# A change to a kernel

A Trainium2 kernel in raw Bass. Each change is traced through the code before it is run; then its result is given, and at the end why.

## The inputs

From the reference program:

~~~python
D_MODEL = 1024
BATCH = 1
SEQ = 1024
DEPTH = 1
DEC_BATCH = 8
DEC_SEQ = 1
PAST_LEN = 8192
PAGE_SIZE = 128
POOL_WIDTH = D_MODEL // 2
POOL_WINDOWS = (2, 4, 8, 16)
N_POOL_GROUPS = len(POOL_WINDOWS)
POOL_GROUP_DIM = POOL_WIDTH // N_POOL_GROUPS
POOL_STATE_LEN = max(POOL_WINDOWS) - 1
N_HEADS = 8
QK_NOPE_DIM = 64
QK_ROPE_DIM = 32
QK_HEAD_DIM = QK_NOPE_DIM + QK_ROPE_DIM
V_HEAD_DIM = 64
MLA_WIDTH = N_HEADS * V_HEAD_DIM
Q_LORA_RANK = 384
KV_LORA_RANK = 256
MIX_WIDTH = POOL_WIDTH + MLA_WIDTH
IN_WIDTH = POOL_WIDTH + Q_LORA_RANK + KV_LORA_RANK + QK_ROPE_DIM
D_FF = 2816
CONV_WIDTH = 3
CONV_STATE_LEN = CONV_WIDTH - 1
ROPE_BASE = 10000.0
RMS_EPS = 1e-6
Q_BLOCK = 128
kernel_name = "hymba_pool_mla_convffn_step"
~~~

The reference program's inputs, by name, type and shape:

~~~text
x_prompt: float32 [1, 1024, 1024]
x_sample: float32 [8, 1, 1024]
cache_ckv: float32 [1, 640, 128, 256]
cache_kpe: float32 [1, 640, 128, 32]
state_pool: float32 [1, 8, 15, 512]
state_conv: float32 [1, 8, 2, 2816]
page_table: int32 [8, 64]
g_mix: float32 [1, 1024]
w_in: float32 [1, 1024, 1184]
g_q_a: float32 [1, 384]
w_uq: float32 [1, 384, 768]
g_qn: float32 [1, 80]
g_kv_a: float32 [1, 256]
w_uk: float32 [1, 256, 8, 64]
g_kn: float32 [1, 80]
w_uv: float32 [1, 256, 8, 64]
w_pool: float32 [1, 4, 128, 128]
s_pool: float32 [1, 512]
g_out: float32 [1, 1024]
w_o: float32 [1, 1024, 1024]
g_ffn: float32 [1, 1024]
w_gate: float32 [1, 1024, 2816]
w_up: float32 [1, 1024, 2816]
conv_w: float32 [1, 3, 2816]
conv_b: float32 [1, 2816]
w_down: float32 [1, 2816, 1024]
~~~

## The kernel

This version passes the check below. Parts that the changes do not touch are left out, as marked.

~~~python
from contextlib import ExitStack
import numpy as np
import concourse.bass as bass
from concourse import mybir
F32 = mybir.dt.float32
F32R = mybir.dt.float32r
I32 = mybir.dt.int32
ALU = mybir.AluOpType
ACT = mybir.ActivationFunctionType
AX = mybir.AxisListType
P = 128
D = 1024
DC = D // P
SEQ = 1024
# ... lines 15 to 17 left out
TOK = SEQ + NB
NT = SEQ // P + 1
PT = NT - 1
# ... lines 21 to 23 left out
NH, DN, DR, DV = 8, 64, 32, 64
# ... lines 25 to 30 left out
FF = 2816
FC = FF // P
# ... lines 33 to 58 left out
    def sem(self, name):
        return SEMAPHORES.alloc(self.nc, f"{self.tag}_{name}")
POST = [(0, 1, 0) for _ in range(NT)]
class Steps:
    def __init__(self, eng, sem, base=None):
        self.eng, self.sem, self.n, self.base = eng, sem, 0, base
# ... lines 65 to 74 left out
def newton_rsqrt(dve, step, out, mean, guess, tmp):
    step(dve.tensor_tensor(tmp, guess, guess, ALU.mult))
    step(dve.tensor_tensor(tmp, tmp, mean, ALU.mult))
    step(dve.tensor_scalar(tmp, tmp, -0.5, 1.5, ALU.mult, ALU.add))
    return dve.tensor_tensor(out, tmp, guess, ALU.mult)
def project_in(nc, io, keep):
# ... lines 81 to 83 left out
    with ExitStack() as stack:
# ... lines 85 to 137 left out
        def _(sp):
# ... lines 139 to 163 left out
            for n, i in enumerate(ORDER):
                if n >= 2 and n + 2 < NT:
                    load_x(n + 2)
                rows = P if i < PT else NB
# ... lines 168 to 170 left out
                sp.dma_start(dst("ckv", RK), ckv_nat[0:rows, n % 2, :]).then_inc(stored_kv[n % 2], 16)
# ... lines 172 to 180 left out
                sp.dma_start(dst("kpe", DR), keep.kpe[0:rows, i, :]).then_inc(stored_pe, 16)
# ... lines 182 to 188 left out
        def _(act):
# ... lines 190 to 219 left out
            def kept(n):
                i = ORDER[n]
                cols = slice(i * P, (i + 1) * P)
# ... lines 223 to 232 left out
                nc.scalar.activation(keep.cqT[:, :, cols], tr[:, bq, 0:RQ].rearrange("p (g t) -> p g t", t=P),
                                     ACT.Copy).then_inc(q_kept, 1)
                act.wait_ge(kv_turned, n + 1)
                nc.scalar.activation(keep.ckvT[:, :, cols], tr[:, bk, 0:RK].rearrange("p (g t) -> p g t", t=P),
# ... lines 237 to 333 left out
        def _(dve):
# ... lines 335 to 338 left out
            def norm_x(n):
                at = slice(n, n + 1)
                dve.wait_ge(gx_done, n + 1)
                step(nc.vector.tensor_scalar(tx[:, at], ssx[:, at], 1.0 / D, EPS, ALU.mult, ALU.add))
# ... lines 343 to 353 left out
            def latents(n):
                b = n % 2
                dve.wait_ge(u_out, n + 1)
                step(nc.vector.tensor_scalar(tl[:, n, 0:1], ssl[:, n, 0:1], 1.0 / RQ, EPS, ALU.mult, ALU.add))
                step(nc.vector.tensor_scalar(tl[:, n, 1:2], ssl[:, n, 1:2], 1.0 / RK, EPS, ALU.mult, ALU.add))
# ... lines 359 to 398 left out
        def _(pool):
# ... lines 400 to 408 left out
            def rotate(n):
# ... lines 410 to 418 left out
                nc.gpsimd.tensor_tensor(keep.kpe[:, i, HR:DR], rot[:, 2, :], rot[:, 3, :], ALU.add).then_inc(roped, 1)
# ... lines 420 to 434 left out
def make_heads(nc, io, keep):
    with ExitStack() as stack:
# ... lines 437 to 464 left out
        T = c.ps("T", [P, 2, 512])
# ... lines 466 to 494 left out
        def _(pe):
            def project(i):
                cols = slice(i * P, (i + 1) * P)
# ... lines 498 to 500 left out
                for k in range(2):
                    nc.tensor.matmul(K[:, i % 2, :], keep.ckvT[:, k, cols], w_uk[:, k, :],
# ... lines 503 to 505 left out
                for k in range(RQ // P):
                    for g in range(2):
                        last = nc.tensor.matmul(Q[:, i % 2, g, 0:4 * DH], keep.cqT[:, k, cols],
                                                w_uq[:, k, g * 4 * DH:(g + 1) * 4 * DH], start=(k == 0), stop=(k == 2))
                last.then_inc(projected, 1)
            def bank(n):
                if n >= 2:
                    pe.wait_ge(unit_out, n - 1)
                return T[:, n % 2, :]
            def turn(i):
                cols = slice(i * P, (i + 1) * P)
                for u in range(5):
# ... lines 518 to 520 left out
                    if u == 0:
                        for k in range(2):
                            last = nc.tensor.matmul(t[:, :], keep.ckvT[:, k, cols], w_uv[:, k, :],
# ... lines 524 to 558 left out
        def _(act):
# ... lines 560 to 581 left out
            def keep_units(i, us):
                for u in us:
# ... lines 584 to 587 left out
                    t = T[:, n % 2, :]
                    heads = t[0:DH, :].rearrange("p (h t) -> p h t", t=P)
                    hs = slice(4 * ((u - 1) % 2), 4 * ((u - 1) % 2) + 4)
                    cols = slice(i * P, (i + 1) * P) if i < PT else slice(SEQ, TOK)
# ... lines 592 to 594 left out
                    elif u < 3:
                        nc.scalar.activation(keep.kT[:, hs, cols], heads[:, :, 0:m], ACT.Copy).then_inc(unit_out, 1)
                    else:
                        if i == 0 and u == 3:
                            act.wait_ge(gains, 1)
                        dst = keep.qT[:, hs, cols] if i < PT else keep.q_new[:, hs, :]
# ... lines 601 to 609 left out
            def keep_pooled(g, j):
# ... lines 611 to 614 left out
                nc.scalar.activation(keep.mixT[:, g, j * F3:(j + 1) * F3], T[:, n % 2, 0:F3], ACT.Copy,
# ... lines 616 to 623 left out
        def _(dve):
            step = Steps(dve, dve_step)
            dve.wait_ge(consts, 16 * NCONST)
            nc.vector.tensor_scalar(keep.index[:], keep.pages[:], float(PAGE // 8), keep.sub_row[:], ALU.mult, ALU.add)
# ... lines 628 to 632 left out
            def sums(i):
                dve.wait_ge(squared, i + 1)
                step(nc.vector.tensor_reduce(ss[:, 0, :], sq_q[:].rearrange("p (h d) -> p h d", d=DH), AX.X, ALU.add))
                step(nc.vector.tensor_reduce(ss[:, 1, :], sq_k[:].rearrange("p (h d) -> p h d", d=DN), AX.X, ALU.add))
                step(nc.vector.tensor_scalar(ss[:, 1, :], ss[:, 1, :], kpe_ss[:, i:i + 1], None, ALU.add))
                nc.vector.tensor_scalar(mean[:], ss[:].rearrange("p a h -> p (a h)"), 1.0 / DH, EPS,
                                        ALU.mult, ALU.add).then_inc(summed, 1)
# ... lines 640 to 657 left out
            def sample_windows():
                dve.wait_ge(state_kept, 1)
                for g, w in enumerate(WINDOWS):
                    last = nc.vector.tensor_reduce(s_sum[:, g, :], keep.usT[:, g, :, HIST + 1 - w:HIST + 1], AX.X, ALU.add)
# ... lines 662 to 679 left out
            step(nc.vector.tensor_reduce(keep.s_own[:], prod, AX.X, ALU.add))
        @block.gpsimd
        def _(pool):
            step = Steps(pool, pool_step)
            pool.wait_ge(consts, 16 * NCONST)
            def rotate(i):
# ... lines 686 to 694 left out
                nc.gpsimd.tensor_tensor(b_, rot[:, 2], rot[:, 3], ALU.add).then_inc(rotated, 1)
                pool.wait_ge(rotated, i + 1)
            def window(g):
                src = keep.uT[:, g, :]
                for j in range(g + 1):
                    w, dst = 1 << j, run[:, j % 2, :]
                    done = 2 * w - 1
                    step(nc.gpsimd.tensor_tensor(dst[:, done:], src[:, done:], src[:, done - w:HIST + SEQ - w], ALU.add))
# ... lines 703 to 713 left out
def attend_prompt(nc, io, keep):
    with ExitStack() as stack:
# ... lines 716 to 723 left out
        T = c.ps("T", [P, 2, 512])
# ... lines 725 to 745 left out
        def _(pe):
# ... lines 747 to 756 left out
            def turn(n):
                for u in range(first_unit[n], first_unit[n + 1]):
# ... lines 759 to 762 left out
                    for j in range(m):
                        last = nc.tensor.transpose(T[:, u % 2, j * P:(j + 1) * P],
# ... lines 765 to 787 left out
        def _(dve):
            dve.wait_ge(mask_in, 16)
            def peak(n):
# ... lines 791 to 793 left out
                nc.vector.tensor_tensor(diag, diag, causal[:], ALU.add).then_inc(masked, 1)
# ... lines 795 to 814 left out
        def keep_unit(u):
            n, a, m = units[u]
            return (pT[:, (n // 2) % 2, n % 2, a * P:(a + m) * P], T[:, u % 2, 0:m * P])
# ... lines 818 to 855 left out
def gather(nc, io, keep, par, b):
    for n in range(CHUNKS):
        s = par * CHUNKS + n
        at = bass.IndirectOffsetOnAxis(ap=keep.index[:, b * CHUNKS + n:b * CHUNKS + n + 1], axis=0)
        for dst, name in ((keep.kpe_slots, "cache_kpe"), (keep.lat, "cache_ckv")):
            rows = io[name][0].rearrange("n (s k) c -> (n s) (k c)", k=8)
            nc.gpsimd.indirect_dma_start(dst[:, s, :], None, rows, at).then_inc(keep.slot_in[s], 16)
def attend_cache(nc, io, keep):
    with ExitStack() as stack:
# ... lines 865 to 922 left out
        def sequences(eng, body, last=None):
# ... lines 924 to 926 left out
        def _(pool):
            def tail(b):
# ... lines 929 to 931 left out
                for n, (a, z) in enumerate(PARTS if b == NB - 1 else ((0, TILES),)):
                    pool.wait_ge(summed, b * TILES + z)
                    pool.wait_ge(pe_summed, b * CHUNKS + z // 8)
                    step(nc.gpsimd.tensor_tensor(mean[:, a:z], ss[:, par, a:z], kss[:, par, a:z].unsqueeze(2)
                                                 .to_broadcast([P, z - a, NH]), ALU.add))
                    nc.gpsimd.tensor_scalar(mean[:, a:z], mean[:, a:z], 1.0 / DH, EPS, ALU.mult, ALU.add)\
# ... lines 938 to 940 left out
                    step(nc.gpsimd.tensor_tensor(raw[:, par, a:z], raw[:, par, a:z], rot[:, par, a:z], ALU.add))
# ... lines 942 to 1129 left out
        def _(dve):
# ... lines 1131 to 1160 left out
            def sums(par, b, n, tiles=(0, 1)):
                for t in tiles:
                    dve.wait_ge(squared, b * TILES + 2 * n + t + 1)
                    nc.vector.tensor_reduce(ss[:, par, 2 * n + t, :], sq[:, t].rearrange("p a (h d) -> p (a h) d", d=DN),
                                            AX.X, ALU.add).then_inc(summed, 1)
                    nc.vector.tensor_copy(raw[:, par, 2 * n + t, :].rearrange("p (a h) -> p a h", a=2),
                                          KK[:, t, :, SCORES[par]]).then_inc(scored, 1)
            def rotary_scores(par, b, n):
# ... lines 1169 to 1173 left out
                nc.vector.tensor_reduce(kss[:, par, 8 * n:8 * n + 8], kpe_sq[:], AX.X, ALU.add)\
                  .then_inc(pe_summed, 1)
            def tail(par, b, n):
# ... lines 1177 to 1189 left out
                elif n == 17:
                    dve.wait_ge(probs_done, b + 1)
                    nc.vector.tensor_reduce(keep.total[:, bass.ds(b, 1), :].rearrange("p o h -> p (o h)"),
                                            probs[:].rearrange("p t h -> p h t"), AX.X, ALU.add)\
# ... lines 1194 to 1207 left out
            nc.vector.tensor_tensor(keep.s_new[0:NB], mine, off, ALU.add)
# ... lines 1209 to 1216 left out
            for s in range(4):
                rows = slice(DR * s, DR * (s + 1))
                last = nc.vector.tensor_copy(keep.q_pe[rows, :, s, :], B[rows].rearrange("p h b -> p b h"))
# ... lines 1220 to 1230 left out
def merge(nc, io, keep):
    with ExitStack() as stack:
# ... lines 1233 to 1260 left out
        OUT = c.ps("OUT", [P, 2, 2, 512])
        SS = c.ps("SS", [P, 2, P])
        T = c.ps("T", [P, 2, 512])
        F = T[:, 0, 0:P].rearrange("p (b c h) -> p b c h", b=NB, c=2)
        L, OT, O = SS[:, 0, 0:NB * NH], OUT[:, 1, 1, 0:4 * NB], T[0:NB, 1, :]
# ... lines 1266 to 1285 left out
        def _(sp):
            def load(i):
# ... lines 1288 to 1296 left out
                else:
                    sp.wait_ge(pad_set, 2)
                    sp.wait_ge(head_stored, 16)
                    with nc.allow_non_contiguous_dma(reason="eight columns of decode tokens"):
# ... lines 1301 to 1311 left out
            with nc.allow_non_contiguous_dma(reason="eight columns of decode tokens"):
# ... lines 1313 to 1324 left out
        def _(pool):
            step = Steps(pool, pool_step)
            for i in range(NT):
                pool.wait_ge(squared, i + 1)
                step(nc.gpsimd.tensor_tensor(sq[:, :, 0:2, :], sq[:, :, 0:2, :], sq[:, :, 2:4, :], ALU.add))
                nc.gpsimd.tensor_tensor(sq[:, :, 0, :], sq[:, :, 0, :], sq[:, :, 1, :], ALU.add).then_inc(chunks_added, 1)
        @block.tensor
        def _(pe):
# ... lines 1333 to 1339 left out
            def turn(i):
                pe.wait_ge(normed, i + 1)
                for u in range(2):
                    if i >= 1:
                        pe.wait_ge(lo_done, 2 * i - 1 + u)
                    for j in range(4):
                        k = 4 * u + j
                        last = nc.tensor.transpose(T[:, u, j * P:(j + 1) * P], h2[:, k * P:(k + 1) * P], keep.ident[:])
# ... lines 1348 to 1368 left out
            for i in range(NT):
                b = i % 2
                pe.wait_ge(m_lo_done, i + 1)
                for a in range(2):
                    if i >= 1:
                        pe.wait_ge(x1_half, 2 * i - 1 + a)
                    for k in range(4 * a, 4 * a + 4):
                        if i == 0:
                            pe.wait_ge(w_lo_done, k + 1)
                        for n, (h, w) in enumerate(((m_hi, w_hi), (m_hi, w_lo), (m_lo, w_hi))):
                            for g in range(2):
                                last = nc.tensor.matmul(OUT[:, a, g, :], h[:, b, k, :], w[:, k, g * 512:(g + 1) * 512],
# ... lines 1381 to 1388 left out
        def _(act):
# ... lines 1390 to 1410 left out
            def hi(i):
                n = P if i < PT else NB
                for u in range(2):
                    act.wait_ge(turned, 2 * i + u + 1)
                    nc.scalar.activation(keep.h_hi[:, 4 * u:4 * u + 4, i * P:i * P + n],
                                         T[:, u, :].rearrange("p (c t) -> p c t", t=P)[:, :, 0:n],
# ... lines 1417 to 1431 left out
        def _(dve):
            step = Steps(dve, dve_step)
            def split(i):
# ... lines 1435 to 1438 left out
                nc.vector.tensor_scalar(mean[:, 0:2], SS[:, :, 0], 1.0 / PW, EPS, ALU.mult, ALU.add).then_inc(averaged, 1)
# ... lines 1440 to 1445 left out
            def add(i, halves):
                b = i % 2
                dve.wait_ge(x_in[b], 16 * (i // 2 + 1))
                for a in halves:
# ... lines 1450 to 1454 left out
                    nc.vector.scalar_tensor_tensor(out=x1[:, b, :], in0=OUT[:, a].rearrange("p g n -> p (g n)"),
                                                   scalar=r_mix[:, b, a:a + 1], in1=x[:, b, :] if a == 0 else x1[:, b, :],
                                                   op0=ALU.mult, op1=ALU.add).then_inc(x1_half, 1)
# ... lines 1458 to 1460 left out
            def norm_x1(i):
                n = P if i < PT else NB
                dve.wait_ge(x_guessed, i + 1)
                step(nc.vector.tensor_scalar(mean[:, 2:3], ssx[:, i:i + 1], 1.0 / D, EPS, ALU.mult, ALU.add))
# ... lines 1465 to 1467 left out
                for u in range(2):
                    dve.wait_ge(hi_done, 2 * i + u + 1)
                    nc.vector.tensor_tensor(keep.h_lo[:, 4 * u:4 * u + 4, i * P:i * P + n],
                                            T[:, u, :].rearrange("p (c t) -> p c t", t=P)[:, :, 0:n],
# ... lines 1472 to 1476 left out
            step(nc.vector.tensor_reduce(total[:], own[:].rearrange("p b h -> p h b"), AX.X, ALU.add))
# ... lines 1478 to 1494 left out
            for i in range(NT):
                add(i, (0,))
                if i + 1 < NT:
                    split(i + 1)
                add(i, (1,))
                norm_x1(i)
def gate_and_up(nc, io, keep):
    with ExitStack() as stack:
# ... lines 1503 to 1508 left out
        taps = c.sb("taps", [P, FC, 20])
        newc = keep.newc
        rows = keep.gT[0:20, FC - 3:FC, :].rearrange("p c t -> p (c t)")[:, 0:FF]
        GU = c.ps("GU", [P, 6, 512])
        T = c.ps("T", [P, FC, 20])
# ... lines 1514 to 1522 left out
        def chunks(eng, body):
            body(0, True, False)
            with eng.Fori(1, FC - 1) as f:
                body(f, False, False)
            body(FC - 1, False, True)
        @block.sync
        def _(sp):
# ... lines 1530 to 1533 left out
            sp.dma_start(rows[0:16, :], io["state_conv"][0].rearrange("b r c -> (b r) c")).then_inc(rows_in, 16)
            sp.dma_start(rows[16:19, :], io["conv_w"][0]).then_inc(rows_in, 16)
            sp.dma_start(rows[19:20, :], io["conv_b"]).then_inc(rows_in, 16)
# ... lines 1537 to 1539 left out
            with sp.Fori(1, FC) as f:
# ... lines 1541 to 1544 left out
        def _(pe):
            def chunk(f, first, last):
                for kind in range(2):
# ... lines 1548 to 1557 left out
                    if first and kind == 0:
                        pe.wait_ge(rows_in, 48)
                        for n in range(FC):
                            ins = nc.tensor.transpose(T[:, n, :], rows[:, n * P:(n + 1) * P], keep.ident[0:20, 0:20])
                        ins.then_inc(turned, 1)
            chunks(pe, chunk)
        @block.scalar
        def _(act):
            def hi(kind, n_in):
                act.wait_ge(raw_in[kind], n_in)
                nc.scalar.activation(w_hi[:, kind], raw[kind], ACT.Copy).then_inc(hi_done[kind], 1)
            hi(0, 16)
            hi(1, 16)
            act.wait_ge(padded, 1)
            def chunk(f, first, last):
                act.wait_ge(ready[0], f + 1)
                if not first:
                    act.wait_ge(convolved, f)
                nc.scalar.activation(gate[:, 2:2 + TOK].rearrange("p (j t) -> p j t", j=3), GU[:, 0:3, 0:F3], ACT.Copy)\
                  .then_inc(gate_copied, 1)
                if not last:
                    hi(0, f * 16 + 32)
                act.wait_ge(convolved, f + 1)
                nc.scalar.activation(sig, acc, ACT.Exp, scale=-1.0).then_inc(exped, 1)
                if not last:
                    act.wait_ge(ready[1], f + 1)
                    hi(1, f * 16 + 32)
            chunks(act, chunk)
        @block.vector
        def _(dve):
            LINKS = 5
            nc.vector.memset(gate[:, 0:2], 0.0).then_inc(padded, 1)
            def lo(kind, f):
                dve.wait_ge(hi_done[kind], f + 1)
                nc.vector.tensor_tensor(w_lo[:, kind], raw[kind], w_hi[:, kind].bitcast(F32),
                                        ALU.subtract).then_inc(lo_done[kind], 1)
            lo(0, 0)
            lo(1, 0)
            dve.wait_ge(turned, 1)
            nc.vector.tensor_copy(taps[:], T[:]).then_inc(kept, 1)
            dve.wait_ge(kept, 1)
            def chunk(f, first, last):
                done = [0]
                def link(ins):
                    ins.then_inc(dve_step, 1)
                    done[0] += 1
                    dve.wait_ge(dve_step, f * LINKS + done[0])
                at = lambda a, z: taps[:, bass.ds(f, 1), a:z].rearrange("p o n -> p (o n)")
                state = taps[:, bass.ds(f, 1), 0:2 * NB].rearrange("p o (b r) -> p (o b) r", r=2)
                if not first:
                    dve.wait_ge(multiplied, f)
                dve.wait_ge(gate_copied, f + 1)
                link(nc.vector.tensor_scalar(acc, gate[:, 2:2 + TOK], at(18, 19), at(19, 20), ALU.mult, ALU.add))
                nc.vector.tensor_scalar(newc[:, bass.ds(f, 1), :].rearrange("p o n -> p (o n)"),
                                        gate[:, SEQ:SEQ + 2 + NB], 1.0, None, ALU.mult)
                for k in (1, 0):
                    nc.vector.scalar_tensor_tensor(out=acc[:, 0:SEQ], in0=gate[:, k:k + SEQ], scalar=at(16 + k, 17 + k),
                                                   in1=acc[:, 0:SEQ], op0=ALU.mult, op1=ALU.add)
                    ins = nc.vector.scalar_tensor_tensor(out=acc[:, SEQ:TOK], in0=state[:, :, k],
                                                         scalar=at(16 + k, 17 + k), in1=acc[:, SEQ:TOK],
                                                         op0=ALU.mult, op1=ALU.add)
                    if k == 1:
                        link(ins)
                    else:
                        ins.then_inc(convolved, 1)
                if not last:
                    lo(0, f + 1)
                dve.wait_ge(convolved, f + 1)
                dve.wait_ge(exped, f + 1)
                link(nc.vector.tensor_scalar(sig, sig, 1.0, None, ALU.add))
                link(nc.vector.reciprocal(sig, sig))
                link(nc.vector.tensor_tensor(acc, acc, sig, ALU.mult))
                dve.wait_ge(ready[1], f + 1)
                nc.vector.tensor_tensor(keep.gT[:, bass.ds(f, 1), :].rearrange("p o (j t) -> p (o j) t", j=3),
                                        acc.rearrange("p (j t) -> p j t", j=3), GU[:, 3:6, 0:F3], ALU.mult)\
                  .then_inc(multiplied, 1)
                if not last:
                    lo(1, f + 1)
            chunks(dve, chunk)
def down(nc, io, keep):
    with ExitStack() as stack:
        c = Ctx(nc, stack, "dn")
# ... lines 1640 to 1647 stand in the diff
        raw = [keep.down_raw[:, 0, :], keep.down_raw[:, 1, :]] + [more[:, n, :] for n in range(RING - 2)]
        w_hi = c.sb("w_hi", [P, 2, D], F32R)
        w_lo = c.sb("w_lo", [P, 2, D], F32R)
        g_hi = c.sb("g_hi", [P, 2, TILE3 * P], F32R)
        g_lo = c.sb("g_lo", [P, 2, TILE3 * P], F32R)
        y = c.sb("y", [P, TILE3, D])
        y_s = c.sb("y_s", [P, QD])
        OUT = c.ps("OUT", [P, TILE3, 2, 512])
        T = c.ps("T", [P, 2, 512])
        w_in = [*keep.down_in, *(c.sem(f"w_in{n}") for n in range(2, RING))]
        x_in = [c.sem(f"x_in{n}") for n in range(TILE3)]
        stored = [c.sem(f"stored{n}") for n in range(TILE3)]
        x_s_in, y_s_set, y_s_stored = c.sem("x_s_in"), c.sem("y_s_set"), c.sem("y_s_stored")
# ... lines 1661 to 1670 stand in the diff
        def uses(t):
            return sum(a + t < z for a, z in RUNS)
        def quarter(n):
            return slice(32 * n, 32 * n + NB), slice(n * QD, (n + 1) * QD)
        @block.sync
        def _(sp):
            for m, (q, f) in enumerate(CHUNKS_ALL):
                if m < 2:
# ... lines 1679 to 1685 stand in the diff
        def _(pool):
            def load_x(q):
                if q == 0:
                    pool.wait_ge(new_kept, len(NEW))
                    pool.dma_start(io["new_conv_prompt"][0, 0], new_rows[0:2, :]).then_inc(new_stored, 16)
                    pool.dma_start(io["new_conv_sample"][0, :, 1, :], new_rows[2:2 + NB, :]).then_inc(new_stored, 16)
                    pool.wait_ge(new_stored, 32)
                a, z = RUNS[q]
                for t in range(z - a):
                    if q >= 1:
                        pool.wait_ge(stored[t], 16 * q)
                    pool.dma_start(y[:, t, :], keep.x_dram[a + t]).then_inc(x_in[t], 16)
                if q == DECODE:
                    pool.wait_ge(y_s_set, 1)
                    for n in range(QUARTERS):
                        rows, cols = quarter(n)
                        pool.dma_start(y_s[rows, :], keep.x_dram[PT, 0:NB, cols]).then_inc(x_s_in, 16)
            def store(q):
                a, z = RUNS[q]
                for t in range(z - a):
                    i = a + t
                    pool.wait_ge(added, i + 1)
                    pool.dma_start(io["y_prompt"][0, i * P:(i + 1) * P, :], y[:, t, :]).then_inc(stored[t], 16)
            for q in range(PASSES):
# ... lines 1710 to 1719 stand in the diff
            pool.wait_ge(y_s_stored, 16 * QUARTERS)
        @block.tensor
        def _(pe):
            def turn_new(u):
                a, z = NEW[u]
                if u >= 2:
                    pe.wait_ge(new_kept, u - 1)
                for f in range(a, z):
                    last = nc.tensor.transpose(T[0:2 + NB, u % 2, (f - a) * P:(f - a + 1) * P], keep.newc[:, f, :],
                                               keep.ident[:])
                last.then_inc(new_turned, 1)
# ... lines 1731 to 1737 stand in the diff
                                            start=(f == 0), stop=(f == FC - 1))
                last.then_inc(used_s, 1)
            for m, (q, f) in enumerate(CHUNKS_ALL):
                a, z = RUNS[q]
                b = m % 2
# ... lines 1743 to 1750 stand in the diff
                        pe.wait_ge(added, (q - 1) * TILE3 + t + 1)
                    for k, (g, w) in enumerate(((g_hi, w_hi), (g_hi, w_lo), (g_lo, w_hi))):
                        for h in range(2):
# ... lines 1754 to 1759 stand in the diff
            def keep_new(us):
                for u in us:
                    a, z = NEW[u]
                    act.wait_ge(new_turned, u + 1)
                    nc.scalar.activation(new_rows[:, a * P:z * P], T[0:2 + NB, u % 2, 0:(z - a) * P], ACT.Copy)\
                      .then_inc(new_kept, 1)
            for m, (q, f) in enumerate(CHUNKS_ALL):
                a, z = RUNS[q]
                b = m % 2
                landed(act, m)
                if m >= 2:
                    act.wait_ge(used, m - 1)
                nc.scalar.activation(w_hi[:, b, :], raw[m % RING], ACT.Copy).then_inc(w_hi_done, 1)
                if m == 0:
                    keep_new((0, 1))
                nc.scalar.activation(g_hi[:, b, 0:(z - a) * P], keep.gT[:, f, a * P:z * P], ACT.Copy).then_inc(g_hi_done, 1)
                if m < 2:
                    keep_new(((2, 3), (4, 5))[m])
        @block.vector
        def _(dve):
# ... lines 1780 to 1786 stand in the diff
            nc.vector.memset(y_s[:], 0.0).then_inc(y_s_set, 1)
            for m, (q, f) in enumerate(CHUNKS_ALL):
                a, z = RUNS[q]
# ... lines 1790 to 1804 stand in the diff
def program(nc, io):
    with ExitStack() as stack:
        c = Ctx(nc, stack, "keep")
        keep = Keep()
        SEMAPHORES.taken = []
        keep.mixed_dram = nc.dram_tensor("mixed_scratch", (P, MIX // P, TOK), F32, kind="Internal").ap()
        keep.x_dram = nc.dram_tensor("x_scratch", (NT, P, D), F32, kind="Internal").ap()
        keep.ident = c.sb("ident", [P, P])
        keep.ones = c.sb("ones", [P, P])
        keep.sub_row = c.sb("sub_row", [P, 1])
        keep.fold = c.sb("fold", [P, NH])
        keep.own = c.sb("own", [NB, NB, NH])
        keep.g_out = c.sb("g_out", [P, DC])
        keep.total = c.sb("total", [P, NB, NH])
        keep.ctx = c.sb("ctx", [P, NB, RK])
        keep.q_s = keep.ctx[0:NB].rearrange("p b c -> p (b c)")[:, NH * DH:2 * NH * DH].rearrange("p (h d) -> p h d", h=NH)
        keep.w_uv = c.sb("w_uv", [P, RK // P, NH * DV])
        keep.gate_raw = keep.w_uv[:].rearrange("p c (a n) -> p (c a) n", n=P)
        keep.down_raw = keep.ctx[:].rearrange("p (t a) c -> p t (a c)", t=2)
        with ExitStack() as attention:
            c = Ctx(nc, attention, "attn")
            keep.w_uk = c.sb("w_uk", [P, RK // P, NH * DN])
            keep.s_own = c.sb("s_own", [NB, NH])
            keep.pages = c.sb("pages", [P, PAST // CHUNK * NB], I32)
            keep.index = c.sb("index", [P, PAST // CHUNK * NB], I32)
            keep.q_new = c.sb("q_new", [DH, NH, NB])
            keep.s_new = c.sb("s_new", [P, NB, NH])
            keep.q_pe = c.sb("q_pe", [P, NB, 4, NH])
            keep.qa_hi = c.sb("qa_hi", [P, 2, NB, NH], F32R)
            keep.qa_lo = c.sb("qa_lo", [P, 2, NB, NH], F32R)
            keep.ckv_s = c.sb("ckv_s", [P, RK])
            with ExitStack() as late:
                c = Ctx(nc, late, "late")
                keep.cos = c.sb("cos", [P, NT, HR])
                keep.sin = c.sb("sin", [P, NT, HR])
                keep.kpe = c.sb("kpe", [P, NT, DR])
                keep.room = c.sb("room", [P, NH * TOK])
                keep.qT = keep.room[0:DH, :].rearrange("p (h t) -> p h t", h=NH)
                with ExitStack() as mid:
                    c = Ctx(nc, mid, "mid")
                    keep.uT = c.sb("uT", [P, len(WINDOWS), HIST + SEQ])
                    keep.usT = c.sb("usT", [P, len(WINDOWS), NB, HIST + 1])
                    keep.cqT = c.sb("cqT", [P, RQ // P, NT * P])
                    keep.ckvT = c.sb("ckvT", [P, RK // P, NT * P])
                    project_in(nc, io, keep)
                    keep.kT = c.sb("kT", [DH, NH, SEQ])
                    keep.v = c.sb("v", [P, PT, NH * DV])
                    keep.mixT = c.sb("mixT", [P, MIX // P, TOK])
                    make_heads(nc, io, keep)
                    attend_prompt(nc, io, keep)
            SEMAPHORES.recycle(nc)
            with ExitStack() as decode:
                c = Ctx(nc, decode, "dec")
                keep.lat = c.sb("lat", [P, 2 * CHUNKS, 8 * RK])
                keep.kpe_slots = c.sb("kpe_slots", [P, 2 * CHUNKS, 8 * DR])
                keep.slot_in = [c.sem(f"slot_in{n}") for n in range(2 * CHUNKS)]
                attend_cache(nc, io, keep)
        SEMAPHORES.recycle(nc)
        with ExitStack() as mlp:
            c = Ctx(nc, mlp, "mlp")
            keep.newc = c.sb("newc", [P, FC, 2 + NB])
            keep.gate_in = c.sem("gate_in")
            keep.down_in = [c.sem(f"down_in{n}") for n in range(2)]
            with ExitStack() as hidden:
                far = Ctx(nc, hidden, "mlp")
                keep.h_hi = far.sb("h_hi", [P, DC, TOK], F32R, side="right")
                keep.h_lo = far.sb("h_lo", [P, DC, TOK], F32R, side="right")
                merge(nc, io, keep)
                keep.gT = c.sb("gT", [P, FC, TOK])
                gate_and_up(nc, io, keep)
            down(nc, io, keep)
_OUTS = [
    ("y_prompt", (1, SEQ, D)), ("y_sample", (NB, 1, D)),
    ("new_ckv_prompt", (1, 1, SEQ, RK)), ("new_kpe_prompt", (1, 1, SEQ, DR)),
    ("new_pool_prompt", (1, 1, HIST, PW)), ("new_conv_prompt", (1, 1, 2, FF)),
    ("new_ckv_sample", (1, NB, 1, RK)), ("new_kpe_sample", (1, NB, 1, DR)),
    ("new_pool_sample", (1, NB, HIST, PW)), ("new_conv_sample", (1, NB, 2, FF)),
]
def constants():
    pos = np.zeros((NT, P), np.float32)
# ... lines 1885 to 1906 left out
    arrays, io = {}, {}
# ... lines 1908 to 1910 left out
        io[name] = nc.dram_tensor(f"in_{name}", a.shape, mybir.dt.from_np(a.dtype), kind="ExternalInput").ap()
    for name, shape in _OUTS:
        io[name] = nc.dram_tensor(f"out_{name}", shape, F32, kind="ExternalOutput").ap()
# ... lines 1914 to 1916 left out
~~~

## The check

Each version is built for the chip and then run in the instruction-level simulator with its race detector on. The run must end, and the outputs must be finite and agree with the reference within bounds. A version can fail by a data race, a semaphore race, a deadlock, NaN or inf, wrong values, a read of memory that it has not written, or a refusal by the build. The simulator fills memory that was never written with NaN and refuses most reads of bytes that still belong to an earlier tile.

## Change 1, to the kernel above

~~~diff
--- before.py
+++ after.py
@@ -1640,8 +1640,9 @@
         TILE3 = 3
         RUNS = ((0, 3), (3, 6), (6, 8))
         PASSES = len(RUNS)
-        DECODE = PASSES - 1
+        DECODE = 1
         QUARTERS, QD = 4, D // 4
+        GROUP = 2
         RING = 6
         CHUNKS_ALL = [(q, f) for q in range(PASSES) for f in range(FC)]
         more = c.sb("raw", [P, RING - 2, D])
@@ -1661,10 +1662,11 @@
         w_hi_done, w_lo_done, g_hi_done, g_lo_done = (c.sem("w_hi_done"), c.sem("w_lo_done"), c.sem("g_hi_done"),
                                                       c.sem("g_lo_done"))
         used, used_s, added, added_s = c.sem("used"), c.sem("used_s"), c.sem("added"), c.sem("added_s")
+        finished = c.sem("finished")
         new_rows = y[0:2 + NB].rearrange("p t n -> p (t n)")[:, 0:FF]
         new_turned, new_kept, new_stored = c.sem("new_turned"), c.sem("new_kept"), c.sem("new_stored")
         NEW = [(a, min(a + 4, FC)) for a in range(0, FC, 4)]
-        S_OUT = OUT[:, TILE3 - 1, 0, 0:QD]
+        S_OUT = T[:, 1, 0:QD]
         block = stack.enter_context(nc.Block())
         def landed(eng, m):
             eng.wait_ge(w_in[m % RING], 16 * (m // RING + 1))
@@ -1679,7 +1681,7 @@
                     continue
                 if m >= RING:
                     sp.wait_ge(w_lo_done, m - RING + 1)
-                    if m - RING >= DECODE * FC:
+                    if 0 <= m - RING - DECODE * FC < FC:
                         sp.wait_ge(used_s, m - RING - DECODE * FC + 1)
                 sp.dma_start(raw[m % RING], io["w_down"][0, f * P:(f + 1) * P, :]).then_inc(w_in[m % RING], 16)
         @block.gpsimd
@@ -1710,10 +1712,11 @@
                 if q >= 1:
                     store(q - 1)
                 load_x(q)
-            pool.wait_ge(added_s, 1)
-            for n in range(QUARTERS):
-                rows, cols = quarter(n)
-                pool.dma_start(io["y_sample"][:, 0, cols], y_s[rows, :]).then_inc(y_s_stored, 16)
+                if q == DECODE + 1:
+                    pool.wait_ge(added_s, 1)
+                    for n in range(QUARTERS):
+                        rows, cols = quarter(n)
+                        pool.dma_start(io["y_sample"][:, 0, cols], y_s[rows, :]).then_inc(y_s_stored, 16)
             store(PASSES - 1)
             for t in range(TILE3):
                 pool.wait_ge(stored[t], 16 * uses(t))
@@ -1731,7 +1734,7 @@
             def decode(m, f):
                 landed(pe, m)
                 if f == 0:
-                    pe.wait_ge(added, DECODE * TILE3)
+                    pe.wait_ge(new_kept, len(NEW))
                 for n in range(QUARTERS):
                     rows, cols = quarter(n)
                     last = nc.tensor.matmul(S_OUT[rows], keep.gT[:, f, SEQ:TOK], raw[m % RING][:, cols],
@@ -1743,8 +1746,9 @@
                 if m < 2:
                     for u in ((0, 1, 2, 3), (4, 5))[m]:
                         turn_new(u)
-                if q == DECODE:
-                    decode(m, f)
+                if q == DECODE and f % GROUP == GROUP - 1:
+                    for n in range(GROUP):
+                        decode(m - GROUP + 1 + n, f - GROUP + 1 + n)
                 pe.wait_ge(g_lo_done, m + 1)
                 for t in range(z - a):
                     if q >= 1 and f == 0:
@@ -1754,6 +1758,8 @@
                             last = nc.tensor.matmul(OUT[:, t, h, :], g[:, b, t * P:(t + 1) * P],
                                                     w[:, b, h * 512:(h + 1) * 512],
                                                     start=(f == 0 and k == 0), stop=(f == FC - 1 and k == 2))
+                    if f == FC - 1 and a + t + 1 < z:
+                        last.then_inc(finished, 1)
                 last.then_inc(used, 1)
         @block.scalar
         def _(act):
@@ -1780,7 +1786,10 @@
             def add(q):
                 a, z = RUNS[q]
                 for t in range(z - a):
-                    dve.wait_ge(used, (q + 1) * FC)
+                    if a + t + 1 < z:
+                        dve.wait_ge(finished, a + t + 1 - q)
+                    else:
+                        dve.wait_ge(used, (q + 1) * FC)
                     dve.wait_ge(x_in[t], 16 * (q + 1))
                     nc.vector.tensor_tensor(y[:, t, :], y[:, t, :], OUT[:, t].rearrange("p z n -> p (z n)"),
                                             ALU.add).then_inc(added, 1)
@@ -1790,15 +1799,16 @@
                 b = m % 2
                 if q >= 1 and f == 1:
                     add(q - 1)
+                if q == DECODE + 1 and f == 2:
+                    dve.wait_ge(used_s, FC)
+                    dve.wait_ge(x_s_in, 16 * QUARTERS)
+                    nc.vector.tensor_tensor(y_s[:], y_s[:], S_OUT, ALU.add).then_inc(added_s, 1)
                 dve.wait_ge(w_hi_done, m + 1)
                 nc.vector.tensor_tensor(w_lo[:, b, :], raw[m % RING], w_hi[:, b, :].bitcast(F32),
                                         ALU.subtract).then_inc(w_lo_done, 1)
                 dve.wait_ge(g_hi_done, m + 1)
                 nc.vector.tensor_tensor(g_lo[:, b, 0:(z - a) * P], keep.gT[:, f, a * P:z * P],
                                         g_hi[:, b, 0:(z - a) * P].bitcast(F32), ALU.subtract).then_inc(g_lo_done, 1)
-            dve.wait_ge(used_s, FC)
-            dve.wait_ge(x_s_in, 16 * QUARTERS)
-            nc.vector.tensor_tensor(y_s[:], y_s[:], S_OUT, ALU.add).then_inc(added_s, 1)
             add(PASSES - 1)
 class Keep:
     pass
~~~

### Trace

1. Hunks in order.
- DECODE goes from 2 to 1, and GROUP = 2 is new. RUNS, RING = 6 and the 66 chunks stay, with m = 22q + f.
- Semaphore `finished` is new. `S_OUT` moves from `OUT[:, 2, 0, 0:256]` to `T[:, 1, 0:256]`.
- SP: the `used_s` gate on a reload of `raw` is bounded to 22 chunks.
- Pool: the `y_s` stores move inside the loop, at q == 2.
- PE `decode`: the wait on `added` becomes `new_kept >= 6`.
- PE main loop: decode is issued in pairs, at odd f of q = 1.
- PE: `finished` is incremented for each tile of a run but the last.
- DVE `add`: waits on `finished`, or on `used` for the last tile.
- DVE: the `y_s` addition moves to q = 2, f = 2, and its old place at the tail is removed.

2. Decode pairs. At m = 23 (f = 1) PE runs decode(22, 0) and decode(23, 1). A middle trip, m = 33 (f = 11), runs 32 and 33. The last, m = 43 (f = 21), runs 42 and 43. f covers 0..21 once each and in order, so `start=(f == 0)` and `stop=(f == FC - 1)` still bound the group, and `used_s` ends at 22.

3. Can SP overwrite `raw` before the late decode reads it? Chunk 22 is in slot 4, and its slot is reloaded by m = 28. There m - RING - DECODE*FC = 0, so SP waits `used_s >= 1`. That comes from decode(22), issued at m = 23. Load 49 waits `used_s >= 22`. Load 50 replaces chunk 44, which has no decode, so the bound is right. `w_lo_done >= m - 5` covers the ACT and DVE readers, because w_lo follows w_hi of that chunk.

4. Does this gate deadlock? Load 28 needs PE to reach m = 23, which needs chunks 22 and 23 landed. Load 23 waits only `w_lo_done >= 18`. Load 29 waits `used_s >= 2`, also from m = 23. Load 30 needs m = 25, and chunks 24 and 25 have already been loaded before it. There is no cycle. For `landed(pe, 22)`, `w_in[4] >= 64` cannot be met by load 28, since that load is issued after decode(22).

5. `finished`. PE increments it at f = 21 where a + t + 1 < z: t = 0, 1 of run 0 (values 1, 2), t = 0, 1 of run 1 (3, 4) and t = 0 of run 2 (5). DVE waits a + t + 1 - q: 1, 2; then 3+0+1-1 = 3 and 4; then 6+0+1-2 = 5. The last tiles wait `used` at 22, 44 and 66. The instruction carrying `finished` is never the one carrying `used`. While DVE reads OUT tile t, PE writes tile t+1, which is in other banks, as each tile takes `[2, 512]` fp32, two whole banks. Counts and banks both agree.

6. Is the next pass held back? At q = 1, f = 0, PE waits `added >= t + 1` before tile t. DVE reaches `add(0)` at f = 1 after doing g_lo of m = 22, and needs only run 0's matmuls. ACT's w_hi for m = 23 waits `used >= 22`, from run 0. This progresses. At q = 2 the waits are `added >= 4..6`, supplied by `add(1)` at m = 45.

7. Pool. q = 1: `store(0)` waits `added` 1..3, then `load_x(1)` loads y and, as q == DECODE, the four `y_s` quarters after `y_s_set`. q = 2: `store(1)`, `load_x(2)`, then `added_s >= 1`. DVE provides `added_s` at m = 46 after `used_s >= 22` and `x_s_in >= 64`, both reachable from pass 1. `store(2)` follows and `added` reaches 8 at the tail. No wait was left behind by the removed blocks.

8. Does decode collide with other users of T bank 1? `turn_new` writes `T[0:10, u % 2, ...]` for u = 0..5, and ACT reads them in `keep_new`. ACT finishes all six by m = 1, and decode(22) waits `new_kept >= 6`. DVE reads S_OUT only after `used_s >= 22`, when PE writes T no more. There is no PSUM collision. The start flag clears bits in the quadrants it writes, and the four quarters are in different quadrants, so none clears another's.

9. Who writes the bytes DVE reads? The instruction is `nc.vector.tensor_tensor(y_s[:], y_s[:], S_OUT, ALU.add)`. `y_s` is [128, 256] and S_OUT is `T[:, 1, 0:QD]`, all 128 partitions. Decode writes `S_OUT[rows]` with rows `slice(32 * n, 32 * n + NB)` and stationary `keep.gT[:, f, SEQ:TOK]`, 8 columns: partitions 0..7, 32..39, 64..71, 96..103. The transposes write T at partitions 0..9 only. Partitions 10..31, 40..63, 72..95 and 104..127 of T bank 1 therefore have no writer in `down`.

10. Did the former address have a writer? `OUT[:, 2, 0, 0:256]` was filled on all 128 partitions by the prompt matmuls of tile 2 in runs 0 and 1, since `g[:, b, t*P:(t+1)*P]` gives 128 output rows, and run 2 has no tile 2. The idle rows held finite, written data there. The move to T loses that cover.

11. Could anything else fill those rows? `y_s` is memset, but that is the SBUF operand; no memset of T is printed. The has_written behaviour sets bits on the inactive partitions of a quadrant but leaves their data untouched, as the Trainium skill's PSUM page states. OUT takes six banks and T two, so T covers banks used by earlier phases or never written. Either case is bytes that `down`'s T never wrote. The stores take only `y_s[rows, :]`, so the junk would not reach `y_sample`, yet the read itself happens.

12. Operand legality. The DVE addition has one PSUM input and an SBUF output, both fp32. One more semaphore is taken; the total cannot be formed from the printed lines. PSUM and SBUF sizes do not change.

13. Weighing. The semaphore changes, ring gating and bank sharing close. The remaining fault is on every schedule: at m = 46 DVE reads 88 partitions of T bank 1 that this tensor never had written. The forecast is a refused read of unwritten or stale PSUM; NaN noticed on the way is the lesser alternative.

Verdict before the run: it reads memory that it has not written, or goes out of bounds (chance of passing: 7 in 100).

### Result

The version read memory that it had not written, or went out of bounds.

~~~text
RuntimeError: Attempt to read data for psum tensor dn_T (id: 19) accessed memory that's potentially conflicting with
  - ca_CT (line 58, 
~~~

## Trying a fix

Step 9 found it: the addition reads all 128 partitions of `S_OUT`, while `dn_T` (id 19) holds writes on few. The message, cut after "line 58,", names older tensor `ca_CT`. Reading only each quarter's eight rows suffices.

~~~diff
--- before.py
+++ after.py
@@ -1714,5 +1714,5 @@
                 load_x(q)
                 if q == DECODE + 1:
-                    pool.wait_ge(added_s, 1)
+                    pool.wait_ge(added_s, QUARTERS)
                     for n in range(QUARTERS):
                         rows, cols = quarter(n)
@@ -1803,5 +1803,7 @@
                     dve.wait_ge(used_s, FC)
                     dve.wait_ge(x_s_in, 16 * QUARTERS)
-                    nc.vector.tensor_tensor(y_s[:], y_s[:], S_OUT, ALU.add).then_inc(added_s, 1)
+                    for n in range(QUARTERS):
+                        rows, cols = quarter(n)
+                        nc.vector.tensor_tensor(y_s[rows, :], y_s[rows, :], S_OUT[rows], ALU.add).then_inc(added_s, 1)
                 dve.wait_ge(w_hi_done, m + 1)
                 nc.vector.tensor_tensor(w_lo[:, b, :], raw[m % RING], w_hi[:, b, :].bitcast(F32),
~~~

Each addition reads partitions 32n to 32n + 7, exactly the rows that the decode matmuls write and the `y_s` loads fill, so no stale byte is read. The four increments match Pool's wait for four, and the additions touch disjoint rows. No memory or semaphore is added. The remaining risk is a second fault hidden by this one, in the `finished` waits or the delayed decode reads; their counts and orders close on paper. Chance of passing: 90 in 100.

The patched version passed the check.

The run confirms that the slice-wise additions and Pool's wait for four increments pass together; it was not run on a chip. The patch cures the fault: no idle row of `S_OUT` is read any more. It gives up the single addition for four, keeps the paired decode and the early `y_s` stores, and adds no semaphore. The `y_s` memset stays, though no later instruction now uses its zeros. Neither hunk was tested alone.

## Why change 1 failed

The deciding rule is the stated check: the simulator refuses most reads of bytes that still belong to an earlier tile, and this addition's read is one it refuses. Before the change the same full-height addition was protected, because the 128-row prompt matmuls of tile 2 in runs 0 and 1 had written every partition of the old address.

On a chip only the checker objects: the stores take only `y_s[rows, :]`, and the VectorE page gives each partition its own lane, so junk in idle rows cannot reach `y_sample`.

The trace in hindsight. The forecast was right. Step 9 decided it by setting the full-height read against the four 8-row writes; step 10 explained why the old address was safe. Two numbers are false. Step 13 says "88 partitions"; the ranges in step 9 sum to 22 + 24 + 24 + 24 = 94. Step 6 says "the waits are `added >= 4..6`"; run 2 has two tiles, so PE waits 4 and 5 only. Step 6 also says that `add(0)` "needs only run 0's matmuls"; it waits for `x_in[t]` too, which Pool's `load_x(0)` supplies, so progress is unaffected. Step 11 left open earlier-phase or never-written bytes; the message settles that some belong to an earlier tensor. The patched version keeps the `finished` counts, the ring gate and the paired decode, which supports steps 2 to 7, apart from the slips named in step 6, in the simulator only.

To carry over. When an accumulator written in row slices moves to another PSUM tensor, compare the full partition range of its reader with every write to the new address. Rows filled by another user at the old address may have no writer at the new one.
